# A change to a kernel

A Trainium2 kernel in raw Bass. Each change is traced through the code before it is run; then its result is given, and at the end why.

## The inputs

From the reference program:

~~~python
D_MODEL = 1024
BATCH = 1
SEQ = 512
DEPTH = 1
D_MIX = D_MODEL
CONV_CH = D_MIX // 2
CONV_WIDTH = 31
FOX_HEADS = 8
FOX_HEAD_DIM = 64
FOX_WIDTH = FOX_HEADS * FOX_HEAD_DIM
Q_BLOCK = 128
N_MEM = 256
MEM_HEADS = 4
MEM_HEAD_DIM = 128
MEM_INNER = MEM_HEADS * MEM_HEAD_DIM
D_FF = 4 * D_MODEL
EPS = 1e-6
NEG_INF = -1e30
IN_COLS = 2 * CONV_CH + 3 * FOX_WIDTH + FOX_HEADS
DEPTH_2 = 2
N_MIXERS = 2
N_MLA_LAYERS = (DEPTH_2 + 1) // N_MIXERS
N_HYENA_LAYERS = DEPTH_2 // N_MIXERS
MLA_HEADS = 8
QK_NOPE_DIM = 128
QK_ROPE_DIM = 64
V_HEAD_DIM = 128
Q_LORA_RANK = 384
KV_LORA_RANK = 256
MLA_IN_DIM = Q_LORA_RANK + KV_LORA_RANK + QK_ROPE_DIM
ROPE_THETA = 10000.0
HYENA_ORDER = 2
HYENA_EMB_DIM = 33
HYENA_FILTER_WIDTH = 64
HYENA_FAST_DECAY = 0.3
HYENA_SLOW_DECAY = 1.5
HYENA_TARGET = 1e-2
SHORT_CONV_WIDTH = 3
D_FF_2 = 2816
FFN_CONV_WIDTH = 3
NORM_EPS = 1e-5
RMS_EPS = 1e-6
DEEPNORM_ALPHA = (2.0 * DEPTH_2) ** 0.25
DEEPNORM_BETA = (8.0 * DEPTH_2) ** -0.25
def setup_inputs(seed=0):
    out = dict(first_inputs(seed))
    for name, value in second_inputs(seed + 1).items():
        if name != "x":
            out[name + "_2"] = value
    return out
def setup_inputs(seed=0):
    import zlib
    import numpy as np
    out = dict(_drawn_inputs(seed))
    spreads = {}
    factors = {'mla_g_q_2': 8.0,
     'mla_g_kv_2': 8.0,
     'hy_freq_2': 4.566,
     'hy_d_bias_2': 4.884,
     'ln1_b_2': 2.675}
    for name, (base, spread) in spreads.items():
        noise = np.random.default_rng([zlib.crc32(name.encode()), seed]).standard_normal(out[name].shape)
        drawn = base * np.exp(spread * noise) if base else spread * noise
        out[name] = __import__('jax').numpy.asarray(drawn.astype(out[name].dtype))
    for name, factor in factors.items():
        out[name] = (out[name] * factor).astype(out[name].dtype)
    return out
~~~

## The kernel

This version passes the check below. Parts that the changes do not touch are left out, as marked.

~~~python
from contextlib import ExitStack
import numpy as np
import concourse.bass as bass
from concourse import mybir
F = mybir.dt.float32
R = mybir.dt.float32r
I32 = mybir.dt.int32
ALU = mybir.AluOpType
ACT = mybir.ActivationFunctionType
AX = mybir.AxisListType.X
S = 512
D = 1024
ALPHA = float(np.float32((2.0 * 2) ** 0.25))
MAGIC = 12582912.0
# ... lines 15 to 18 left out
TURN = 6.283185
# ... lines 20 to 55 left out
CH = {}
# ... lines 57 to 62 left out
    def then_inc(self, sem, n):
        return self
QUIET = Quiet()
class Values:
# ... lines 67 to 70 left out
    def up(self, sem, *names, by=1):
        n = self.count[id(sem)] = self.count.get(id(sem), 0) + by
        for name in names:
            self.value[name] = (sem, n)
        return sem, by
    def now(self, sem):
        return sem, self.count.get(id(sem), 0)
    def at(self, *name):
        if not self.final:
            return None, 0
        return self.value[name]
class Lane:
    def __init__(self, eng):
        self.eng, self.passed = eng, {}
    def wait_ge(self, sem, value):
        if self.eng is None or self.passed.get(id(sem), 0) >= value:
            return
        self.eng.wait_ge(sem, value)
        self.passed[id(sem)] = value
    def mm(self, out, lhs, rhs, start, stop, shared=False):
        if self.eng is None:
            return QUIET
        if shared:
            return self.eng.matmul(out, lhs, rhs, start=start, stop=stop, skip_group_check=True)
        return self.eng.matmul(out, lhs, rhs, start=start, stop=stop)
# ... lines 96 to 101 left out
    def act(self, out, src, fn, scale=1.0, bias=0.0, total=None):
        if self.eng is None:
            return QUIET
        if total is not None:
            return self.eng.activation(out, src, fn, bias=bias, scale=scale, accum_out=total)
        if fn == ACT.Copy:
            return self.eng.activation(out, src, fn, scale=scale)
        return self.eng.activation(out, src, fn, scale=scale, bias=bias)
# ... lines 110 to 113 left out
    def ts(self, out, a, s1, s2, o1, o2=None):
        if self.eng is None:
            return QUIET
        if s2 is None:
            return self.eng.tensor_scalar(out, a, s1, None, o1)
        return self.eng.tensor_scalar(out, a, s1, s2, o1, o2)
    def stt(self, out, a, s, b, o1, o2):
        if self.eng is None:
            return QUIET
        return self.eng.scalar_tensor_tensor(out=out, in0=a, scalar=s, in1=b, op0=o1, op1=o2)
    def low(self, out, src, high):
        return self.tt(out, src, high.bitcast(F), ALU.subtract)
# ... lines 126 to 137 left out
        self.n, self.order, self.slot, self.before = n, [], {}, {}
# ... lines 139 to 141 left out
        self.before[name] = self.order[k - self.n] if k >= self.n else None
# ... lines 143 to 194 left out
def build(nc, t):
# ... lines 196 to 201 left out
    with es:
        psum = [es.enter_context(nc.psum_tensor(f"ps{i}", [128, 512], F)) for i in range(8)]
        acc, act_tile, dve_tile, pool_tile = sem("acc"), sem("act_tile"), sem("dve_tile"), sem("pool_tile")
# ... lines 205 to 215 left out
        V = Values()
        up, at, now = V.up, V.at, V.now
# ... lines 218 to 228 left out
        SM = sb("SM", 77, [128, 256])
        TMP = [sb(f"TMP{i}", 78 + 2 * i, [128, 512]) for i in range(6)]
# ... lines 231 to 238 left out
        H3H = sb("H3H", A + 112, [64, 512], R)
        H3L = sb("H3L", A + 114, [64, 512], R)
# ... lines 241 to 333 left out
        def bank(*group):
            return psum[bank_of[group]]
# ... lines 336 to 350 left out
        def tensor_program(pe):
            turn, held, tenant, begun = [0], set(), [None] * 8, set()
            def open_bank(*group, hold=False):
                while turn[0] % 8 in held:
                    turn[0] += 1
                i = turn[0] % 8
                turn[0] += 1
                if hold:
                    held.add(i)
                if tenant[i] is not None:
                    pe.wait_ge(*at("free", *tenant[i]))
                tenant[i] = group
                bank_of[group] = i
                return psum[i]
# ... lines 365 to 379 left out
            def column_sum(parts, nb=4):
                for group, ap, need, freed, done in parts:
                    ps = bank(*group) if group in begun else open_bank(*group, hold=True)
                    pe.wait_ge(*at(*need))
                    for b in range(nb):
                        ins = pe.mm(ps[:, b:b + 1], ap[:, blk(b)], ONE[:, 0:1], group not in begun and b == 0,
                                    done is not None, shared=True)
                    begun.add(group)
                    if freed and done:
                        ins.then_inc(*up(acc, ("tf", *freed), done))
                    elif freed:
                        ins.then_inc(*up(acc, ("tf", *freed)))
                    elif done:
                        ins.then_inc(*up(acc, done))
                    if done:
                        close(*group)
            def spread(*group, slot, nb=4):
                ps = open_bank(*group)
                pe.wait_ge(*at("col", *group))
                for b in range(nb):
                    ins = pe.mm(ps[:, blk(b)], SM[:, slot + b:slot + b + 1].to_broadcast([128, 128]), IDT[:],
                                b == 0, b == nb - 1, shared=True)
                ins.then_inc(*up(acc, group))
            def total(*group, ap, need):
                ps = open_bank(*group)
                pe.wait_ge(*at(*need))
                pe.mm(ps[:], ONE[:], ap, True, True).then_inc(*up(acc, group))
            def gemm(group, chunks, KT, MT, operand, need, after=None, between=None, base=0, head=True):
                def step(ps, m, k, wh, wl):
                    col = (k * MT + m) * 128
                    pe.wait_ge(*at(*need(k)))
                    return pe.mm3(ps[:], wh[:, col:col + 128], wl[:, col:col + 128], *operand(k), k == 0, k == KT - 1)
                for c, n in enumerate(chunks):
                    wh, wl = chunk(n)
                    if c == 0 and head:
                        ps = [open_bank(group, base + m, hold=True) for m in range(MT)]
                        for k in range(KT):
                            for m in range(MT):
                                ins = step(ps[m], m, k, wh, wl)
                                if k == KT - 1:
                                    ins.then_inc(*up(acc, (group, base + m), *[("w_used", n)] * (m == MT - 1)))
                                    if after:
                                        after(base + m)
                                    close(group, base + m)
                            if between and k < KT - 1:
                                between(k)
                    else:
                        for m in range(MT):
                            g = base + c * MT + m
                            ps = open_bank(group, g)
                            for k in range(KT):
                                ins = step(ps, m, k, wh, wl)
                            ins.then_inc(*up(acc, (group, g), *[("w_used", n)] * (m == MT - 1)))
                            if after:
                                after(g)
# ... lines 435 to 453 stand in the diff
                           True, True).then_inc(*up(acc, ("h", sgn, o, q, c)))
            def spectrum(n, o, kind, part, nm, between=None):
                wh, wl = chunk(n)
                for c in range(2):
                    for m in range(nm):
                        ps = open_bank("sp", o, kind, m, c)
# ... lines 460 to 466 left out
                        ins.then_inc(*up(acc, ("sp", o, kind, m, c), *last))
                        if between and m < 2:
                            between(c, m)
# ... lines 470 to 482 left out
            ps = open_bank("f")
            for k in range(8):
                pe.wait_ge(*at("hn", 0, k))
                ins = pe.mm3(ps[0:8, :], FH[:, 8 * k:8 * k + 8], FL[:, 8 * k:8 * k + 8], *feat(k), k == 0, k == 7)
            ins.then_inc(*up(acc, ("f",)))
            column_sum([(("xcol",), DG, ("xacc", 7), None, ("xcol",))])
            spread("rs", 0, slot=4)
            def turn_f(n):
                if n == 0:
                    ps = open_bank("ft_")
                    pe.wait_ge(*at("fs_"))
                    for b in range(4):
                        ins = pe.turn(ps[:, 8 * b:8 * b + 8], FZ[:, blk(b)], IDT[0:8, 0:8])
                    ins.then_inc(*up(acc, ("ft_",)))
                if n == 1:
                    ps = open_bank("eb")
                    pe.wait_ge(*at("e0"))
# ... lines 500 to 506 stand in the diff
            for k in range(4):
                ins = pe.mm(ps[0:8, 128 * k:512], SM[:, 128 + 8 * k:136 + 8 * k], DG[:, 0:512 - 128 * k], k == 0, k == 3)
            ins.then_inc(*up(acc, ("cum",)))
            gemm("ag", CH["win_ag"][2:4], 8, 2, feat, lambda k: ("hn", 0, k), base=4, head=False)
            vb = [open_bank("v", b) for b in range(4)]
            for c, n in enumerate(CH["win_v"]):
                wh, wl = chunk(n)
                for b in range(4):
# ... lines 515 to 518 left out
                    if c == 1:
                        ins.then_inc(*up(acc, ("v", b), *[("w_used", n)] * (b == 3)))
                if c == 0:
                    ins.then_inc(*up(acc, ("w_used", n)))
            def qk_tile(n):
# ... lines 524 to 526 left out
                ps = open_bank("qk", n)
                for k in range(8):
                    col = (2 * k + n % 2) * 128
                    ins = pe.mm3(ps[:], wh[:, col:col + 128], wl[:, col:col + 128], *feat(k), k == 0, k == 7)
                ins.then_inc(*up(acc, ("qk", n), *[("w_used", CH["win_qk"][n // 2])] * (n % 2)))
            def fox_s(h):
                pb, j, ab, g = 64 * (h % 2), h // 2, 32 * (h % 4), h // 4
                for i in range(4):
                    nk = 128 * (i + 1)
                    if i != 1:
                        open_bank("fs", h, max(i, 1))
                    ps = logits(h, i)
                    qs, hd = blk(i), slice(pb, pb + 64)
# ... lines 540 to 544 left out
                    pe.mm(ps, QA[ab:ab + 4, g, qs], KA[ab:ab + 4, g, 0:nk], False, False)
                    ins = pe.mm(ps[:, nk - 128:nk], IDR[:], MKR[:], False, True)
                    if i:
                        ins.then_inc(*up(acc, ("fs", h, i)))
            def fox_t(h):
                for j in range(4):
                    if j < 3:
                        ps = open_bank("ft", h, j)
# ... lines 553 to 556 left out
                    if j != 2:
                        ins.then_inc(*up(acc, ("ft", h, min(j, 2))))
            def fox_pv(h):
                ps = open_bank("fo", h)
                for j in range(4):
                    q = slice(TOFS[j] + 128 * j, TOFS[j] + 512)
# ... lines 563 to 566 left out
                ins.then_inc(*up(acc, ("fo", h)))
            def mem_k(c):
                n = CH["w_mk"][c]
                wh, wl = chunk(n)
                for m in range(2):
                    ps = open_bank("mk", 2 * c + m)
# ... lines 573 to 577 left out
                    ins.then_inc(*up(acc, ("mk", 2 * c + m), *[("w_used", n)] * m))
# ... lines 579 to 612 left out
            for c, n in enumerate(CH["w_mv"]):
                wh, wl = chunk(n)
                for b in range(2):
# ... lines 616 to 619 left out
                    if c == 1:
                        ins.then_inc(*up(acc, ("mv", b), *[("w_used", n)] * b))
                if c == 0:
                    ins.then_inc(*up(acc, ("w_used", n)))
            def mem_q(n):
# ... lines 625 to 627 left out
                for k in range(8):
                    col = (2 * k + n % 2) * 128
                    pe.wait_ge(*at("hn", 1, k))
                    ins = pe.mm3(ps[:], wh[:, col:col + 128], wl[:, col:col + 128], *feat(k), k == 0, k == 7)
                ins.then_inc(*up(acc, ("mq", n), *[("w_used", w)] * (n % 2)))
            def mem_s(h):
                for i in range(4):
# ... lines 635 to 637 left out
                    pe.mm3(ps[:, 0:256], QMH[:, h, blk(i)], QML[:, h, blk(i)], KMH[:, h, :], KML[:, h, :],
                           True, True).then_inc(*up(acc, ("ms_", h, i)))
            def mem_t(h):
                for j in range(2):
# ... lines 642 to 645 left out
                    ins.then_inc(*up(acc, ("mt", h, j)))
            def mem_pv(h):
# ... lines 648 to 652 left out
                ins.then_inc(*up(acc, ("mo", h)))
# ... lines 654 to 673 left out
            def down(group, chunks, after):
# ... lines 675 to 680 left out
                for c, n in enumerate(chunks[:-1]):
                    wh, wl = chunk(n)
                    for kk in range(2):
# ... lines 684 to 686 left out
                        ins.then_inc(*up(acc, (group, "used", k), *[("w_used", n)] * kk))
                wh, wl = chunk(chunks[-1])
                for m in range(8):
                    for kk in range(2):
                        ins = step(m, 2 * len(chunks) - 2 + kk, kk, wh, wl)
                    ins.then_inc(*up(acc, (group, m), *[("w_used", chunks[-1])] * (m == 7)))
# ... lines 693 to 707 left out
            def mla_uq(p):
                n = CH["uq"][p]
                wh, wl = chunk(n)
                for m in range(4):
# ... lines 712 to 717 left out
                    ins.then_inc(*up(acc, ("uq", p, m), *[("w_used", n)] * (m == 3)))
            def mla_k(p):
                wh, wl = chunk(CH["ukv"][p])
                for m in range(2):
# ... lines 722 to 727 left out
                    ins.then_inc(*up(acc, ("kn", p, m)))
            def mla_v(p):
                n = CH["ukv"][p]
                wh, wl = chunk(n)
                for b in range(4):
# ... lines 733 to 737 left out
                    ins.then_inc(*up(acc, ("v2", p, b), *[("w_used", n)] * (b == 3)))
            def mla_s(h):
                p, hh = h // 2, h % 2
                hd = slice(64 * hh, 64 * hh + 64)
                for i in range(4):
# ... lines 743 to 748 left out
                    pe.mm3(ps[:], QRH[hd, blk(i)], QRL[hd, blk(i)], KRH[hd, :], KRL[hd, :],
                           False, True).then_inc(*up(acc, ("ls", h, i)))
            def mla_t(h):
                for j in range(4):
# ... lines 753 to 756 left out
                    ins.then_inc(*up(acc, ("lt", h, j)))
            def mla_pv(h):
# ... lines 759 to 764 left out
                ins.then_inc(*up(acc, ("lo", h)))
# ... lines 766 to 795 left out
            def ffn(l):
                gemm(("fu", l), CH[f"up2_{l}"], 8, 2, feat, lambda k: ("hn", 4 if l == 0 else 6, k))
                down(("fd", l), CH[f"down2_{l}"], lambda n: after_deep(2 * l + 1, n, 2))
                deep_norm(2 * l + 1)
            gemm("lw", CH["mla_o"], 8, 2, feat, lambda k: ("lom", k), lambda n: after_deep(0, n, 1))
            deep_norm(0)
            ffn(0)
            def turn_z(o, j):
                ps = open_bank("tz", o, j)
# ... lines 805 to 807 left out
                ins.then_inc(*up(acc, ("tz", o, j), ("tf", "zt", o, j)))
# ... lines 809 to 811 left out
            gemm("hy", CH["hy_in"], 8, 2, feat, lambda k: ("hn", 5, k), after_hy)
            for o in range(2):
                n = CH["dft_z"][o]
                wh, wl = chunk(n)
                for m in range(4):
                    for part in range(2):
                        odd = 2 * (part ^ (m // 2))
                        for c in range(2):
                            ps = open_bank("zf", o, m, part, c)
# ... lines 821 to 826 left out
                            ins.then_inc(*up(acc, ("zf", o, m, part, c), *[("w_used", n)] * (m == 3 and part * c)))
                n = CH["dft_i"][o]
                pss = [open_bank("zi", o, m) for m in range(8)]
# ... lines 830 to 837 left out
                for k in range(4):
                    for m in range(8):
                        ins = istep(m, k)
                    ins.then_inc(*up(acc, ("y_used", o, k)))
                for m in range(8):
                    for k in range(4, 8):
                        ins = istep(m, k)
                    ins.then_inc(*up(acc, ("zi", o, m), *[("w_used", n)] * (m == 7)))
# ... lines 846 to 850 left out
            gemm("ho", CH["hy_o"], 8, 2, lambda k: (HYH[:, k, :], HYL[:, k, :]), lambda k: ("hz", k),
# ... lines 852 to 854 left out
        def scalar_program(act):
            done = [0]
            def weights(n):
                while done[0] <= min(n, len(CHUNKS) - 1):
                    i = done[0]
                    done[0] += 1
                    cols, s = CHUNKS[i][2], i % 2
                    act.wait_ge(*at("w_land", i))
                    if i >= 2:
                        act.wait_ge(*at("w_used", i - 2))
                    act.copy(WH[s][:, 0:cols], W32[s][:, 0:cols]).then_inc(*up(w_high, ("w_high", i)))
            def out(*names):
                return up(act_tile, *names)
            def high(dst, src, name, scale=1.0):
                act.copy(dst, src, scale).then_inc(*out((*name, "hi")))
# ... lines 870 to 878 stand in the diff
                if o == 1:
                    act.wait_ge(*at("h", sgn, 0, 3, 1))
                high(WPH[:, q:q + 512], filter_sum(sgn, o, c), ("wp", sgn, o, c))
            def h_high(sgn, o, c, rb):
                for q in (rb, 2 + rb):
                    act.wait_ge(*at("ht", sgn, o, q, c))
                    if o == 1:
                        act.wait_ge(*at("sp", 0, "s" if sgn else "c", 3, c))
                        if sgn == 0:
# ... lines 888 to 899 stand in the diff
            weights(0)
            h_high(0, 0, 0, 1)
            act.wait_ge(*at("idt"))
            act.copy(IDR[:], IDT[:])
            act.wait_ge(*at("mk"))
            act.copy(MKR[:], TMP[5][:, 0:128]).then_inc(*out(("mkr",)))
            h_high(0, 0, 1, 0)
            weights(1)
            act.wait_ge(*at("wf"))
            high(FH[:], F32[:], ("wfh",))
# ... lines 910 to 921 left out
            def x_high(k):
# ... lines 923 to 925 left out
                act.act(HH[:, k, :], X[:, k, :], ACT.Identity, par("g_mix_pre", k)).then_inc(*out(("hn", 0, k, "hi")))
# ... lines 927 to 952 left out
            def root(sums, slot, eps, nb=4):
                act.wait_ge(*at(*sums))
                act.act(SM[:, slot:slot + nb], bank(*sums)[:, 0:nb], ACT.Sqrt, 1.0, par(eps)).then_inc(
                    *out(("root", *sums), ("free", *sums)))
            def roots_next():
                act.act(SM[:, 255:256], par("one"), ACT.Sqrt)
            def scale_out(name):
                act.wait_ge(*at("rs", name))
                if name == 0:
                    act.wait_ge(*at("e010"))
                act.copy(RS[:], bank("rs", name)[:]).then_inc(*out(("rscale", name), ("free", "rs", name)))
            roots_next()
# ... lines 965 to 970 stand in the diff
            act.wait_ge(*now(act_tile))
            act.act(e1, e1, ACT.Exp, -1.0).then_inc(*out())
            act.wait_ge(*now(act_tile))
            act.act(e1, e1, ACT.Ln, 1.0, par("one")).then_inc(*out(("ln",)))
            def gate(j):
# ... lines 976 to 982 stand in the diff
            act.wait_ge(*at("cum"))
            high(CHI[:], bank("cum")[0:8, :], ("cum_",))
            act.wait_ge(*now(act_tile))
            act.copy(NHI[:], CHI[:].bitcast(F), -1.0).then_inc(*out(("nhi",)))
            act.wait_ge(*at("cum_"))
            act.copy(NLO[:], CLO[:].bitcast(F), -1.0).then_inc(*out(("nlo",)))
# ... lines 989 to 993 left out
            for b in range(4):
                act.wait_ge(*at("v", b))
                act.wait_ge(*at("inv", "xs"))
                act.act(VH[:, b, :], bank("v", b)[:], ACT.Identity, SM[:, 4 + b:5 + b]).then_inc(*out(("vv", b, "hi")))
            def qk_high(n):
# ... lines 999 to 1003 left out
                high((KH if n % 2 else QH)[:, n // 2, :], tmp("qk", n)[:], ("k" if n % 2 else "q", n // 2))
            def expo(group, dst, nk, scale, slot, *need):
# ... lines 1006 to 1009 left out
                act.act(dst, bank(*group)[:, 0:nk], ACT.Exp, scale, SM[:, slot + i:slot + i + 1],
                        SM[:, slot + 4 + i:slot + 5 + i]).then_inc(*out(("exp", *group), ("free", *group)))
            def fox_exp(h):
                for i in range(4):
# ... lines 1014 to 1021 left out
                    act.act(PP[:, POFS[i]:POFS[i] + 128 * (i + 1)], logits(h, i), ACT.Exp, 1.0, SM[:, s:s + 1],
                            SM[:, s + 4:s + 5]).then_inc(*out(("exp", "fs", h, i), *[("free", "fs", h, i)] * (i > 0)))
            def fox_norm(h):
                for i in range(4):
# ... lines 1026 to 1028 left out
                    act.act(p, p, ACT.Identity, SM[:, s:s + 1]).then_inc(*out(("pn", h, i)))
            def fox_turned(h):
                for j in range(3):
# ... lines 1032 to 1035 left out
                    high(PTH[:, q], bank("ft", h, j)[:, 0:q.stop - q.start], ("pt", h, j))
            def fox_high(h):
                hd = slice(64 * (h % 2), 64 * (h % 2) + 64)
                act.wait_ge(*at("fo", h))
                high(QH[hd, h // 2, :], bank("fo", h)[hd, :], ("cat", 4 + h // 2) if h % 2 else ("att", h))
            def mem_k_high(c):
                weights(CH["w_mk"][c] + 1)
                for m in range(2):
                    n = 2 * c + m
                    act.wait_ge(*at("mk", n))
                    high(KMH[:, n, :], bank("mk", n)[:, 0:256], ("km", n))
# ... lines 1047 to 1051 left out
            for h in range(8):
# ... lines 1053 to 1063 left out
                if h == 7:
                    for j in range(4):
# ... lines 1066 to 1068 left out
                        act.wait_ge(*now(act_tile))
# ... lines 1070 to 1095 left out
            def post(s, Y, g2, *need):
                for k in range(8):
# ... lines 1098 to 1102 left out
                    else:
                        act.act(HH[:, k, :], X[:, k, :], ACT.Identity, par(g2, k)).then_inc(*out(("hn", s, k, "hi")))
# ... lines 1105 to 1180 left out
            act.act(SN[:], ANG[:], ACT.Sin).then_inc(*out(("sine",)))
            act.act(AN2[:], ANG[:], ACT.Abs).then_inc(*out())
            act.wait_ge(*now(act_tile))
            act.act(CS[:], AN2[:], ACT.Sin, -1.0, par("halfpi")).then_inc(*out(("cosine",)))
# ... lines 1185 to 1274 left out
            def deep_norm(d, ahead, split=True):
                g, b = (("ln1_g0", "ln1_b0"), ("ln2_g0", "ln2_b0"), ("ln1_g1", "ln1_b1"), ("ln2_g1", "ln2_b1"))[d]
                act.wait_ge(*at("var", d))
                act.act(SM[:, 24:28], SM[:, 24:28], ACT.Sqrt, 1.0, par("eps5")).then_inc(*out(("sd", d)))
# ... lines 1279 to 1313 left out
            def z_high(o, j):
# ... lines 1315 to 1318 left out
                high(ZH[o][:, :, blk(j)], p3, ("zh", o, j))
# ... lines 1320 to 1327 left out
            def y_high(o, k):
# ... lines 1329 to 1334 left out
                else:
                    act.wait_ge(*at("zf", o, 3, 1, 1))
                high(YH[o][k % 4][:], YF[o][:, k, :], ("yh", o, k))
# ... lines 1338 to 1365 left out
        def vector_program(dve):
            taps = [0]
            def out(*names):
                return up(dve_tile, *names)
            def weights(n):
                cols, s = CHUNKS[n][2], n % 2
                h = cols // 2
                dve.wait_ge(*at("w_high", n))
                dve.low(WL[s][:, h:cols], W32[s][:, h:cols], WH[s][:, h:cols]).then_inc(*up(w_low2, ("w_low2", n)))
            def low(dst, src, hi, name, *names):
                dve.wait_ge(*at(*name, "hi"))
                dve.low(dst, src, hi).then_inc(*out(name, *names))
# ... lines 1378 to 1380 left out
            def inverse(sums, slot, names, nb=4):
                dve.wait_ge(*at("root", *sums))
                dve.recip(SM[:, slot + 4:slot + 4 + nb], SM[:, slot:slot + nb]).then_inc(*out(*names))
            dve.fill(ONE[:], 1.0).then_inc(*out(("ones",)))
            dve.wait_ge(*at("f1"))
            dve.ts(SM[0:64, 196:197], SM[0:64, 195:196], 1.0 / TWO_PI, None, ALU.mult).then_inc(*out())
            def reduce_angle(arg, P, *names):
                kq = TMP[4][0:P, :]
                dve.wait_ge(*now(dve_tile))
                dve.ts(kq, arg, 1.0 / TWO_PI, MAGIC, ALU.mult, ALU.add).then_inc(*out())
                dve.wait_ge(*now(dve_tile))
                dve.ts(kq, kq, MAGIC, None, ALU.subtract).then_inc(*out())
                for c in (C1, C2, C3):
                    dve.wait_ge(*now(dve_tile))
                    dve.stt(arg, kq, -c, arg, ALU.mult, ALU.add).then_inc(*out())
# ... lines 1396 to 1410 stand in the diff
                    return
                if c:
                    dve.wait_ge(*at("mkr"))
                if o:
                    dve.wait_ge(*at(f"e00{c}"))
                dve.wait_ge(*at("h", 0, o, 0, c))
                dve.cast(E0[c], bank("h", 0, o, 0, c)[0:1, :]).then_inc(*out(("first", o, c)))
            def h_decay(n):
                sgn, o, c, rb = UNITS[n]
                dve.wait_ge(*at("h", sgn, o, rb, c))
                dve.wait_ge(*at("dec"))
                dve.tt(TMP[n % 2][:], bank("h", sgn, o, rb, c)[:], DEC[:, rb, half(c)], ALU.mult).then_inc(*out())
            def h_mirror(n):
                sgn, o, c, rb = UNITS[n]
                b = bank("h", sgn, o, 2 + rb, c)
                dve.wait_ge(*at("h", sgn, o, 2 + rb, c))
                dve.tt(b[:], b[:], DEC[:, 2 + rb, half(c)], ALU.mult).then_inc(*out(("hd", n)))
            def h_sum(n):
                sgn, o, c, rb = UNITS[n]
                dve.wait_ge(*at("hd", n))
                dve.tt(bank("h", sgn, o, rb, c)[:], TMP[n % 2][:], bank("h", sgn, o, 2 + rb, c)[:], ALU.add).then_inc(
                    *out(("ht", sgn, o, rb, c)))
            def h_difference(n):
                sgn, o, c, rb = UNITS[n]
                b = bank("h", sgn, o, 2 + rb, c)
                dve.tt(b[:], TMP[n % 2][:], b[:], ALU.subtract).then_inc(
                    *out(("ht", sgn, o, 2 + rb, c), *[("tf", "fa", n % 2)] * (n >= 14)))
            def h_low(n, d):
                sgn, o, c, rb = UNITS[n]
                q = 2 * d + rb
                low(HPL[:, sgn, q, half(c)], bank("h", sgn, o, q, c)[:], HPH[:, sgn, q, half(c)],
# ... lines 1442 to 1448 stand in the diff
                if n < 16:
                    h_decay(n)
                if n:
                    h_low(n - 1, 1)
                if n < 16:
                    keep_first(n)
                    h_mirror(n)
# ... lines 1456 to 1458 left out
            for k in range(8):
                dve.wait_ge(*at("hn", 0, k, "hi"))
                dve.stt(HL[:, k, :], X[:, k, :], par("g_mix_pre", k), HH[:, k, :].bitcast(F), ALU.mult,
                        ALU.subtract).then_inc(*out(("hn", 0, k)))
# ... lines 1463 to 1473 left out
            for b in range(4):
                ins = dve.tt(SM[:, 32 + 8 * b:40 + 8 * b], bank("ft_")[:, 8 * b:8 * b + 8], bf, ALU.add)
# ... lines 1476 to 1478 left out
            dve.tt(SM[:, 232:248], bank("eb")[:, 0:16], PAR[:, db:db + 16], ALU.add).then_inc(
                *out(("bias",), ("free", "eb")))
            dve.wait_ge(*at("fz"))
            dve.ts(SM[:, 96:128], SM[:, 32:64], 0.0, None, ALU.min).then_inc(*out())
            dve.wait_ge(*now(dve_tile))
            dve.wait_ge(*at("ln"))
            dve.tt(SM[:, 128:160], SM[:, 96:128], SM[:, 64:96], ALU.subtract).then_inc(*out(("lf",)))
            def convolve(n, upto):
                while n and taps[0] < len(TAPS) and TAPS[taps[0]][0] <= upto:
# ... lines 1488 to 1491 left out
                    if w == 0:
# ... lines 1493 to 1498 left out
                        dve.ts(sums, U[:, j, 0:512], par("conv_w", 31 * j), par("conv_b", j), ALU.mult,
                               ALU.add).then_inc(*out(("tap", j, 0)))
                    elif w < 30:
                        dve.wait_ge(*at("tap", j, w - 1))
                        dve.stt(sums, U[:, j, w:w + 512], par("conv_w", 31 * j + w), sums, ALU.mult,
                                ALU.add).then_inc(*out(("tap", j, w)))
                    else:
                        dve.wait_ge(*at("tap", j, 29))
                        dve.stt(CO[:, j, :], U[:, j, 30:542], par("conv_w", 31 * j + 30), sums, ALU.mult,
                                ALU.add).then_inc(*out(("tap", j, 30), *[("free", "co", j % 2)] * (j > 1)))
            def gated(j):
                dve.wait_ge(*at("ag", 2 * j))
                dve.wait_ge(*at("rscale", 0))
                vacant("sg", j)
                dve.tt(tmp("sg", j)[:], bank("ag", 2 * j)[:], RS[:], ALU.mult).then_inc(
                    *out(("gz", j), ("free", "ag", 2 * j)))
                convolve(6, j - 1)
                dve.wait_ge(*at("ag", 2 * j + 1))
                dve.wait_ge(*at("sgm", j))
                dve.tt(U[:, j, 30:542], bank("ag", 2 * j + 1)[:], tmp("sg", j)[:], ALU.mult).then_inc(
                    *out(("u", j), ("free", "ag", 2 * j + 1), ("tf", "sg", j)))
# ... lines 1520 to 1522 left out
            low(CLO[:], bank("cum")[0:8, :], CHI[:], ("cum_",), ("free", "cum"))
# ... lines 1524 to 1527 left out
            for b in range(4):
                dve.wait_ge(*at("vv", b, "hi"))
                dve.stt(VL[:, b, :], bank("v", b)[:], SM[:, 4 + b:5 + b], VH[:, b, :].bitcast(F), ALU.mult,
                        ALU.subtract).then_inc(*out(("vv", b), ("free", "v", b)))
                convolve(2, 3)
            def qk_out(n):
# ... lines 1534 to 1538 left out
                dve.stt(tmp("qk", n)[:], bank("qk", n)[:], 1.0 if n % 2 else 0.125, RS[:], ALU.mult, ALU.mult).then_inc(
# ... lines 1540 to 1546 left out
            def maximum(group, nk, scale, slot):
# ... lines 1548 to 1551 left out
                dve.wait_ge(*now(dve_tile))
                dve.ts(mx, mx, scale, -1.0, ALU.mult, ALU.mult).then_inc(*out(("max", *group)))
                dve.wait_ge(*at("exp", *group))
                dve.recip(SM[:, slot + 8 + i:slot + 9 + i], SM[:, slot + 4 + i:slot + 5 + i]).then_inc(
                    *out(("rcp", *group)))
            def fox_max(h):
                s = 32 * (h % 2) + 160
                for i in range(4):
                    dve.wait_ge(*at("fs", h, max(i, 1)))
                    dve.rmax(SM[:, s + i:s + i + 1], logits(h, i)).then_inc(*out())
                    if i:
                        mx = SM[:, s + (0 if i == 1 else i):s + i + 1]
                        dve.wait_ge(*now(dve_tile))
                        dve.ts(mx, mx, -1.0, None, ALU.mult).then_inc(
                            *out(("max", "fs", h, i), *[("max", "fs", h, 0)] * (i == 1)))
            def fox_rcp(h):
                s = 32 * (h % 2) + 164
                dve.wait_ge(*at("exp", "fs", h, 3))
                dve.recip(SM[:, s + 4:s + 8], SM[:, s:s + 4]).then_inc(*out(("rcp", "fs", h)))
# ... lines 1571 to 1582 left out
            for h in range(8):
# ... lines 1584 to 1603 left out
                if h == 5:
                    dve.wait_ge(*at("cmu"))
                    for j in range(4):
                        dve.stt(CO[:, j, :], bank("cmu")[:], -1.0 / 512, CO[:, j, :], ALU.mult, ALU.add).then_inc(
# ... lines 1608 to 1620 left out
            def post(s, Y, g, g2):
                inverse(("ys", s), 8, [("col", "rps", s)])
                for k in range(10):
                    if k < 8:
                        dve.wait_ge(*at("rps", s))
                        dve.wait_ge(*at("y", s, k))
                        dve.stt(Y[:, k, :], Y[:, k, :], par(g, k), bank("rps", s)[:], ALU.mult, ALU.mult).then_inc(
# ... lines 1628 to 1631 left out
                    else:
                        j = k - 2
                        dve.wait_ge(*at("hn", s, j, "hi"))
                        if g2 is None:
                            dve.low(HL[:, j, :], X[:, j, :], HH[:, j, :]).then_inc(*out(("hn", s, j)))
                        else:
                            dve.stt(HL[:, j, :], X[:, j, :], par(g2, j), HH[:, j, :].bitcast(F), ALU.mult,
                                    ALU.subtract).then_inc(*out(("hn", s, j)))
            def add_squares(s, Y):
                for k in range(1, 8):
                    dve.wait_ge(*at("hsq", s, k))
                    if k > 1:
                        dve.wait_ge(*now(dve_tile))
# ... lines 1645 to 1651 left out
            def mem_soft(h):
                slot = 32 * (h % 2) + 160
                for i in range(4):
                    maximum(("ms_", h, i), 256, SM[:, 20 + i:21 + i], slot)
                    dve.wait_ge(*now(dve_tile))
                    dve.ts(PM[:, i, :], PM[:, i, :], SM[:, slot + 8 + i:slot + 9 + i], None, ALU.mult).then_inc(
# ... lines 1658 to 1662 left out
            dve.ts(SM[:, 20:24], SM[:, 4:8], MEM_SCALE, None, ALU.mult).then_inc(*out(("mscale",)))
# ... lines 1664 to 1679 left out
            for n in range(32):
# ... lines 1681 to 1685 left out
                dve.wait_ge(*now(dve_tile))
                dve.stt(MID[:, n, :], tm[:], 0.0, tm[:], ALU.max, ALU.mult).then_inc(
# ... lines 1688 to 1695 left out
            dve.wait_ge(*now(dve_tile))
            dve.ts(ANG[:], ANG[:], par("inv"), None, ALU.mult).then_inc(*out())
            reduce_angle(ANG[:], 128, ("angle",))
            dve.wait_ge(*at("sine"))
            dve.ts(SN[:], SN[:], par("sgn"), None, ALU.mult).then_inc(*out(("tab",)))
            def normed(name, group, k, src, g, hi, lo, ready, last):
                dve.wait_ge(*at(group))
                vacant(name, k)
                dve.stt(tmp(name, k)[:], src, par(g, k), bank(group)[:], ALU.mult, ALU.mult).then_inc(
# ... lines 1705 to 1711 left out
            def rope(a, b, t1, t2, freed, name, *names):
                dve.tt(t1, a, CS[:], ALU.mult).then_inc(*out())
                dve.tt(t2, b, SN[:], ALU.mult).then_inc(*out(freed))
                dve.wait_ge(*now(dve_tile))
# ... lines 1716 to 1744 left out
            def mla_soft(h):
                slot = 32 * (h % 2) + 160
                for i in range(4):
                    maximum(("ls", h, i), 512, MLA_SCALE, slot)
                    dve.wait_ge(*now(dve_tile))
                    dve.ts(PA[:, i, :], PA[:, i, :], SM[:, slot + 8 + i:slot + 9 + i], None, ALU.mult).then_inc(
# ... lines 1751 to 1773 left out
            def deep(d, group, n):
                dve.wait_ge(*at(group, n))
                dve.stt(X[:, n, :], X[:, n, :], ALPHA, bank(group, n)[:], ALU.mult, ALU.add).then_inc(
                    *out(("dx", d, n), ("free", group, n)))
                for k in {3: (0,), 4: (1, 2), 5: (3, 4), 6: (5, 6), 7: (7,)}.get(n, ()):
                    dve.wait_ge(*at("cen", d))
                    dve.wait_ge(*at("dx", d, k))
                    dve.stt(X[:, k, :], bank("cen", d)[:], -1.0 / 128, X[:, k, :], ALU.mult, ALU.add).then_inc(
                        *out(("cx", d, k), *[("free", "cen", d)] * (k == 7)))
            def deep_norm(d, split=True):
                mu, va, sq = SM[:, 12:16], SM[:, 24:28], SM[:, 28:32]
                dve.wait_ge(*at("ds", d))
                dve.ts(mu, bank("ds", d)[:, 0:4], 1.0 / D, None, ALU.mult).then_inc(*out(("col", "mu", d), ("free", "ds", d)))
                dve.wait_ge(*now(dve_tile))
                dve.tt(sq, mu, mu, ALU.mult).then_inc(*out())
                dve.wait_ge(*now(dve_tile))
                dve.wait_ge(*at("dq", d))
                dve.tt(va, bank("dq", d)[:, 0:4], sq, ALU.subtract).then_inc(*out(("var", d), ("free", "dq", d)))
                dve.wait_ge(*at("sd", d))
                dve.recip(SM[:, 20:24], va).then_inc(*out(("col", "rstd", d)))
                for k in range(9):
                    if k < 8:
                        dve.wait_ge(*at("mu", d))
                        dve.tt(X[:, k, :], X[:, k, :], bank("mu", d)[:], ALU.subtract).then_inc(
                            *out(*[("free", "mu", d)] * (k == 7)))
                        dve.wait_ge(*now(dve_tile))
# ... lines 1800 to 1805 left out
            def ffn(l):
                for n in range(44):
# ... lines 1808 to 1812 left out
                    dve.ts(o, q[:, 0:512], par(cw, 3 * j), None, ALU.mult).then_inc(*out())
                    dve.wait_ge(*now(dve_tile))
                    dve.stt(o, q[:, 1:513], par(cw, 3 * j + 1), o, ALU.mult, ALU.add).then_inc(*out())
                    dve.wait_ge(*now(dve_tile))
                    dve.stt(o, q[:, 2:514], par(cw, 3 * j + 2), o, ALU.mult, ALU.add).then_inc(
# ... lines 1818 to 1836 left out
            for n in range(24):
# ... lines 1838 to 1840 left out
                dve.ts(y[:], q[:, 0:512], par("w_short", 3 * n), None, ALU.mult).then_inc(*out())
                dve.wait_ge(*now(dve_tile))
                dve.stt(y[:], q[:, 1:513], par("w_short", 3 * n + 1), y[:], ALU.mult, ALU.add).then_inc(*out())
                dve.wait_ge(*now(dve_tile))
                w2 = par("w_short", 3 * n + 2)
                dve.stt(o[:, 0:256], q[:, 2:258], w2, y[:, 0:256], ALU.mult, ALU.add)
                dve.stt(o[:, 511:255:-1], q[:, 258:514], w2, y[:, 256:512], ALU.mult, ALU.add).then_inc(
# ... lines 1848 to 1850 left out
            def y_low(o, k):
                low(YL[o][k % 4][:], YF[o][:, k, :], YH[o][k % 4][:], ("yh", o, k))
            def hy_low(k):
                dve.wait_ge(*at("hz", k, "hi1"))
                dve.low(HYL[:, k, 0:256], VG[0][:, k, 0:256], HYH[:, k, 0:256])
                dve.wait_ge(*at("hz", k, "hi2"))
                dve.low(HYL[:, k, 256:512], VG[0][:, k, 511:255:-1], HYH[:, k, 256:512]).then_inc(*out(("hz", k)))
            for o in range(2):
                for m in range(4):
                    for c in range(2):
# ... lines 1861 to 1863 left out
                        pr, pi = bank("zf", o, m, 0, c), bank("zf", o, m, 1, c)
                        q = [tmp("q", o, m, c, i)[:] for i in range(4)]
                        dve.wait_ge(*at("kb", o, m))
                        dve.wait_ge(*at("zf", o, m, 0, c))
                        vacant("q", o, m, c, 0)
                        dve.tt(q[0], pr[:], kr, ALU.mult).then_inc(*out())
                        dve.wait_ge(*at("zf", o, m, 1, c))
# ... lines 1871 to 1873 left out
                        dve.tt(q[2], pr[:], ki, ALU.mult).then_inc(*out(("free", "zf", o, m, 0, c)))
# ... lines 1875 to 1877 left out
                        dve.tt(q[3], pi[:], kr2, ALU.mult).then_inc(
                            *out(("yi", o, m, c), ("free", "zf", o, m, 1, c), *[("kbu", o, m)] * c))
# ... lines 1880 to 1883 left out
                for m in range(8):
                    ps, db = bank("zi", o, m), SM[:, 232 + 8 * o + m:233 + 8 * o + m]
# ... lines 1886 to 1891 left out
                    dve.stt(v1, v1, db, ps[:, 0:256], ALU.mult, ALU.add).then_inc(*out())
                    dve.stt(v2, v2, db, ps[:, 0:256], ALU.mult, ALU.add).then_inc(*out())
                    dve.wait_ge(*now(dve_tile))
                    dve.tt(v1, v1, ps[:, 256:512], ALU.add).then_inc(*out())
                    dve.tt(v2, v2, ps[:, 256:512], ALU.subtract).then_inc(*out(("zv", o, m), ("free", "zi", o, m)))
                    if m % 2 == 0:
                        dve.wait_ge(*now(dve_tile))
# ... lines 1899 to 1916 left out
        def pool_program(pool):
            done = [0]
            def weights(n):
                while done[0] <= min(n, len(CHUNKS) - 1):
                    i = done[0]
                    done[0] += 1
                    cols, s = CHUNKS[i][2] // (2 if i in SHARED else 1), i % 2
                    pool.wait_ge(*at("w_high", i))
                    step = 512 if i in PIECES else cols
                    for q in range(0, cols, step):
                        p = slice(q, q + step)
                        ins = pool.low(WL[s][:, p], W32[s][:, p], WH[s][:, p])
                    ins.then_inc(*up(w_low, ("w_low", i)))
            def out(*names):
                return up(pool_tile, *names)
            def wp(sgn, o, c):
# ... lines 1933 to 1942 stand in the diff
                q = 1024 * sgn + 512 * c
                pool.wait_ge(*at("wp", sgn, o, c, "hi"))
                pool.low(WPL[:, q:q + 512], filter_sum(sgn, o, c), WPH[:, q:q + 512]).then_inc(
                    *out(("wp", sgn, o, c), *[("tf", "fw", c)] * (sgn and o)))
            wp(0, 0, 0)
            wp(0, 0, 1)
            wp_low(0, 0, 0)
# ... lines 1950 to 1957 left out
            pool.low(FL[:], F32[:], FH[:]).then_inc(*out(("wf_",)))
# ... lines 1959 to 2002 left out
            for k in range(8):
                pool.wait_ge(*at("hm", k, "hi"))
                pool.low(HML[:, k, :], tmp("mn", k)[:, 0:256], HMH[k]).then_inc(*out(("hm", k), ("tf", "mn", k)))
# ... lines 2006 to 2030 left out
            def deep_norm(d):
                for j in (0, 2, 4):
                    pool.wait_ge(*at("hn", 4 + d, j, "hi"))
                    pool.low(HL[:, j, :], X[:, j, :], HH[:, j, :]).then_inc(*out(("hn", 4 + d, j)))
# ... lines 2035 to 2055 left out
            def z_turn(o, j, *need):
# ... lines 2057 to 2060 left out
                pool.tt(tm[:, 256:512], a, b, ALU.subtract).then_inc(*out(("zs", o, j)))
# ... lines 2062 to 2066 left out
            for o in range(2):
                weights(CH["dft_z"][o] + 1)
                for m in range(4):
                    for c in range(2):
# ... lines 2071 to 2076 left out
                        pool.tt(YF[o][:, 2 * m, half(c)], q[0], q[1], ALU.subtract).then_inc(
# ... lines 2078 to 2099 left out
            def weights(*chunks):
                for n in chunks:
                    name, i, cols = CHUNKS[n]
                    if n >= 2:
                        sp.wait_ge(*at("w_high", n - 2))
                        sp.wait_ge(*at("w_low", n - 2))
                        if n - 2 in SHARED:
                            sp.wait_ge(*at("w_low2", n - 2))
                    sp.dma(W32[n % 2][:, 0:cols], t[name][i]).then_inc(*up(w_land[n % 2], ("w_land", n), by=16))
# ... lines 2109 to 2222 left out
def layout(v):
# ... lines 2224 to 2265 left out
        up = v["ffn_w_up_2"][l]
# ... lines 2267 to 2291 left out
    zf = np.concatenate([ln, np.cos(fr * w), -np.sin(fr * w)], 1)[times]
# ... lines 2293 to 2305 left out
    def feat(x):
# ... lines 2307 to 2354 left out
~~~

## The check

Each version is built for the chip and then run in the instruction-level simulator with its race detector on. The run must end, and the outputs must be finite and agree with the reference within bounds. A version can fail by a data race, a semaphore race, a deadlock, NaN or inf, wrong values, a read of memory that it has not written, or a refusal by the build. The simulator fills memory that was never written with NaN and refuses most reads of bytes that still belong to an earlier tile.

## Change 1, to the kernel above

~~~diff
--- before.py
+++ after.py
@@ -435,19 +435,21 @@
             def feat(k):
                 return HH[:, k, :], HL[:, k, :]
             for l in range(3):
-                ps = open_bank("mlp", l)
-                pe.wait_ge(*at("f1"))
-                if l == 0:
-                    pe.wait_ge(*at("zf"))
-                    lhs, rhs = SM[0:33, 0:64], TMP[1][0:33, :]
-                else:
-                    pe.wait_ge(*at("sin", l - 1))
-                    lhs, rhs = SM[0:64, 64 * l:64 * l + 64], TMP[0 if l == 1 else 3][0:64, :]
-                pe.mm(ps[0:64, :], lhs, rhs, True, True).then_inc(*up(acc, ("mlp", l)))
+                for c in range(2):
+                    p = slice(256 * c, 256 * c + 256)
+                    ps = open_bank("mlp", l, c)
+                    pe.wait_ge(*at("f1"))
+                    if l == 0:
+                        pe.wait_ge(*at("zf"))
+                        lhs, rhs = SM[0:33, 0:64], TMP[1][0:33, p]
+                    else:
+                        pe.wait_ge(*at("sin", l - 1, c))
+                        lhs, rhs = SM[0:64, 64 * l:64 * l + 64], TMP[0 if l == 1 else 3][0:64, p]
+                    pe.mm(ps[0:64, 0:256], lhs, rhs, True, True).then_inc(*up(acc, ("mlp", l, c)))
             def make_h(sgn, o, c, rb):
                 for q in (rb, 2 + rb):
                     ps = open_bank("h", sgn, o, q, c)
-                    pe.wait_ge(*at("fh3"))
+                    pe.wait_ge(*at("fh3", q // 2))
                     pe.wait_ge(*at("wp", sgn, o, c))
                     w = 1024 * sgn + 512 * c
                     pe.mm3(ps[:], H3H[:, blk(q)], H3L[:, blk(q)], WPH[:, w:w + 512], WPL[:, w:w + 512],
@@ -500,7 +502,7 @@
                     pe.turn(ps[:, 0:16], EB[:], IDT[0:16, 0:16]).then_inc(*up(acc, ("eb",)))
             reserve("co", 0)
             reserve("co", 1)
-            gemm("ag", CH["win_ag"][0:2], 8, 2, feat, lambda k: ("hn", 0, k), turn_f)
+            gemm("ag", CH["win_ag"][0:2], 8, 2, feat, lambda k: ("hn", 0, k), between=turn_f)
             ps = open_bank("cum")
             pe.wait_ge(*at("lf"))
             pe.wait_ge(*at("tri"))
@@ -870,9 +872,10 @@
             act.wait_ge(*at("ones"))
             act.act(SM[64:128, 255:256], ONE[64:128, 0:1], ACT.Sin)
             def sine(l):
-                a = TMP[3 if l == 1 else 0][0:64, :]
-                act.wait_ge(*at("arg", l))
-                act.act(a, a, ACT.Sin, -TURN).then_inc(*out(("sin", l)))
+                for c in range(2):
+                    a = TMP[3 if l == 1 else 0][0:64, 256 * c:256 * c + 256]
+                    act.wait_ge(*at("arg", l, c))
+                    act.act(a, a, ACT.Sin, -TURN).then_inc(*out(("sin", l, c)))
             def wp_high(sgn, o, c):
                 q = 1024 * sgn + 512 * c
                 act.wait_ge(*at("wpt", sgn, o, c))
@@ -888,12 +891,14 @@
                             act.wait_ge(*at("sp", 0, "x", 0, c))
                     high(HPH[:, sgn, q, half(c)], bank("h", sgn, o, q, c)[:], ("hp", sgn, o, q, c))
             sine(0)
+            sine(1)
             wp_high(0, 0, 0)
-            sine(1)
+            sine(2)
+            for c in range(2):
+                p = slice(256 * c, 256 * c + 256)
+                act.wait_ge(*at("sin", 2, c))
+                high(H3H[:, p], TMP[0][0:64, p], ("fh3", c))
             wp_high(0, 0, 1)
-            sine(2)
-            act.wait_ge(*at("sin", 2))
-            high(H3H[:], TMP[0][0:64, :], ("fh3",))
             wp_high(1, 0, 0)
             wp_high(1, 0, 1)
             h_high(0, 0, 0, 0)
@@ -965,6 +970,7 @@
             weights(2)
             root(("xcol",), 0, "eps6")
             scale_out(0)
+            weights(3)
             z, e1 = SM[:, 32:64], SM[:, 64:96]
             act.wait_ge(*at("fz"))
             act.act(e1, z, ACT.Abs).then_inc(*out())
@@ -976,7 +982,6 @@
                 act.wait_ge(*at("gz", j))
                 g = tmp("sg", j)[:]
                 act.act(g, g, ACT.Sigmoid).then_inc(*out(("sig", j)))
-            weights(3)
             gate(0)
             weights(4)
             gate(1)
@@ -1396,15 +1401,17 @@
                 dve.wait_ge(*now(dve_tile))
                 dve.ts(arg, arg, PI_IN, -PI_IN, ALU.min, ALU.max).then_inc(*out(*names))
             def layer(l):
-                arg, kq = TMP[3 if l == 1 else 0][0:64, :], TMP[4][0:64, :]
-                dve.wait_ge(*now(dve_tile))
-                dve.wait_ge(*at("mlp", l))
-                dve.ts(arg, bank("mlp", l)[0:64, :], SM[0:64, 192 + l:193 + l], SM[0:64, 196:197], ALU.add,
-                       ALU.mult).then_inc(*out(("free", "mlp", l)))
-                dve.wait_ge(*now(dve_tile))
-                dve.ts(kq, arg, MAGIC, None, ALU.add).then_inc(*out())
-                dve.wait_ge(*now(dve_tile))
-                dve.stt(arg, kq, MAGIC, arg, ALU.subtract, ALU.subtract).then_inc(*out(("arg", l)))
+                for c in range(2):
+                    p = slice(256 * c, 256 * c + 256)
+                    arg, kq = bank("mlp", l, c)[0:64, 0:256], TMP[4][0:64, p]
+                    dve.wait_ge(*now(dve_tile))
+                    dve.wait_ge(*at("mlp", l, c))
+                    dve.ts(arg, arg, SM[0:64, 192 + l:193 + l], SM[0:64, 196:197], ALU.add, ALU.mult).then_inc(*out())
+                    dve.wait_ge(*now(dve_tile))
+                    dve.ts(kq, arg, MAGIC, None, ALU.add).then_inc(*out())
+                    dve.wait_ge(*now(dve_tile))
+                    dve.stt(TMP[3 if l == 1 else 0][0:64, p], kq, MAGIC, arg, ALU.subtract, ALU.subtract).then_inc(
+                        *out(("arg", l, c), ("free", "mlp", l, c)))
             def keep_first(n):
                 sgn, o, c, rb = UNITS[n]
                 if sgn or rb:
@@ -1442,7 +1449,9 @@
                     ("hp", sgn, o, q, c), ("free", "h", sgn, o, q, c))
             for l in range(3):
                 layer(l)
-            low(H3L[:], TMP[0][0:64, :], H3H[:], ("fh3",))
+            for c in range(2):
+                p = slice(256 * c, 256 * c + 256)
+                low(H3L[:, p], TMP[0][0:64, p], H3H[:, p], ("fh3", c))
             for n in range(17):
                 if n:
                     h_low(n - 1, 0)
@@ -1933,10 +1942,10 @@
                 c0 = 2048 * o + 512 * c
                 pool.wait_ge(*at("fw"))
                 if o:
-                    pool.wait_ge(*at("fh3"))
+                    pool.wait_ge(*at("fh3", 1))
                     pool.wait_ge(*at("wp", 1 - sgn, sgn, c))
                 if (sgn, o, c) == (1, 0, 1):
-                    pool.wait_ge(*at("mlp", 2))
+                    pool.wait_ge(*at("mlp", 2, 1))
                 pool.tt(filter_sum(sgn, o, c), FW[:, c0:c0 + 512], FW[:, c0 + 1024:c0 + 1536],
                         ALU.subtract if sgn else ALU.add).then_inc(*out(("wpt", sgn, o, c)))
             def wp_low(sgn, o, c):
~~~

### Trace

1. The hunks, in order.
 - PE MLP: each layer's one 512-column matmul becomes two of 256 columns, in banks ("mlp", l, 0) and ("mlp", l, 1). `make_h` waits `("fh3", q // 2)`.
 - PE gemm "ag": `turn_f` goes from `after` to `between`, which moves the ft_ and eb transposes.
 - ACT `sine`: two halves of TMP[0]/TMP[3], names ("sin", l, c).
 - ACT order: sine(1) before wp_high(0,0,0); sine(2) and the two H3H halves before wp_high(0,0,1).
 - ACT `weights(3)`: from before gate(0) to before the fz work.
 - DVE `layer`: halves; the intermediate argument now sits in PSUM, kq in TMP[4], the result in TMP.
 - DVE H3L: two halves.
 - Pool: waits become ("fh3", 1) and ("mlp", 2, 1).

2. MLP first trips. At l=0, c=0 PE takes turn 0, waits f1 and zf, and writes `ps[0:64, 0:256]` from TMP[1][0:33, 0:256]. At c=1 it takes turn 1 with columns 256:512. DVE c=0 waits ("mlp",0,0), then `dve.ts(arg, arg, ...)` reads and writes bank 0 in place. Does PE's c=1 write collide there? It goes to bank 1, and the PSUM collision rule is per bank and quadrant, so no. VectorE may write fp32 to PSUM, and each of the three operations has at most one PSUM tensor input: the last has kq in SBUF and arg in PSUM. Operands all start at partition 0.

3. Arithmetic. The old last line gave (kq-MAGIC)-arg into arg; the new one gives the same into `TMP[3 if l == 1 else 0][0:64, p]`. Each RAW, ts to ts and ts to stt, has `dve.wait_ge(*now(dve_tile))` between. The first ts also waits `now`, covering SM 196. The values are unchanged.

4. Buffers over the layers.
 - l=0 result in TMP[0] half c; ACT waits ("arg",0,c), takes the sine in place and increments ("sin",0,c). PE l=1 reads the same half after ("sin",0,c).
 - l=1 goes to TMP[3], and PE l=2 reads TMP[3].
 - l=2 overwrites TMP[0] half 0 after ("mlp",2,0). Could mlp(1,1) still be reading TMP[0]? Matmuls complete in program order and it was issued before mlp(2,0), so it is done.
 - kq halves are disjoint for c=0 and 1, and reuse at the next l waits `now`.

5. Banks. Six opens replace three, so the first 8 turns are mlp 00,01,10,11,20,21 and two h. The third h opens bank 0 and waits ("free","mlp",0,0), incremented by the stt that is the last reader of that bank. The key has the same form as `tenant[i] = group`. Every later bank shifts by 3 modulo 8; the eight-turn distances and the skipping of held banks are relative, so the reuse pattern stays the same. `reserve` is left out.

6. Order cycles. ACT: sine(0), sine(1), wp_high(0,0,0), sine(2). sine(1) needs DVE layer 1, which needs mlp(1,c), which needs sin(0,c). None needs wp. sine(2) likewise needs only mlp(2,c). Pool's wp(1,0,1) waits mlp(2,1), upstream of which are sine(0) and sine(1), not wp_high. wp_low(0,0,0) waits a high that ACT reaches without Pool work beyond wpt(0,0,0). No cycle in the printed lines.

7. H3. `high(..., ("fh3", c))` names ("fh3",c,"hi"); `low` waits exactly that and names ("fh3",c). `make_h` q=0,1 reads columns 0:256, half 0; q=2,3 reads 256:512, half 1. The index is right. Pool's ("fh3",1) is the later DVE increment, so it implies half 0 as well. ("mlp",2,1) is likewise the later PE read of TMP[3].

8. Does weakening fh3 for q=0 expose something? `h_decay(0)` writes all of TMP[0] and waits only h(...,rb,...) and dec. If unit 0 has rb=0, that h needs only ("fh3",0). The DVE low for half 1, reading TMP[0][0:64, 256:512], is no longer covered by a semaphore. ACT's read of that half is covered: the low itself waited ("fh3",1,"hi"), and the low is ahead of h_decay on DVE. What remains is a same-engine write after read. The Trainium skill's VectorE page says the next op does not start until the pipe empties unless it is not held, and warns only of read-after-write; its PSUM page calls the queue strict FIFO. The later writer cannot overtake reads streamed by the earlier one, so the data stay right. In the kernel, `h_sum(n)` reads bank 2+rb, and `h_difference(n)` rewrites it with no wait of its own; the sum must come first to be correct, though the calls are in omitted lines. This residue is the main uncertainty: a detector that wants a semaphore even here would report a race.

9. `between=turn_f`. In the head chunk, `between(k)` runs for k=0..6; k=0 opens ft_ and waits fs_, k=1 opens eb and waits e0, and 2..6 do nothing. Formerly both ran at k=7. Opening order stays ag0, ag1, ft_, eb with both ag banks held, so nothing lands in an accumulating bank.
 - Can fs_ depend on a later gemm matmul? Its producer is omitted, and it plausibly needs ACT's root and rscale, which stand behind `weights(2)`, waiting w_used 0. If chunk 0 were win_ag[0], whose w_used comes at k=7, this would hang.
 - `h_high` at o=1 waits ("sp",0,...), and DVE completes all units before the hn lows, so the o=0 spectra and their chunks precede the ag gemm. Chunk 0 is thus most likely a spectrum chunk, already used.
 - ACT's later calls agree: `weights(4)`, needing w_used 2, stands between gate(0) and gate(1), which suits chunk 2 as win_ag[0].
 - e0 derives from the filter work by its name; its producer is omitted.

10. `weights(3)` earlier. It waits w_land 3 and w_used 1. With chunk 1 a spectrum chunk these are already on the way. WH[1] is overwritten only after w_used 1. fz now comes from the early ft_, and ln follows; neither feeds w_used 1. Moving the conversion earlier helps win_ag[1] and drops no wait.

11. Other waits. No printed reader keeps the old names ("mlp", l), ("sin", l), ("arg", l) or ("fh3",). The eb read by DVE still waits in omitted lines; only its arrival is earlier.

12. Weighing. Values, names, bank frees and halves are consistent. The riskiest accesses are h_decay(0)'s write of TMP[0] behind the half-1 H3L low, closed by in-order VectorE execution after `low` has waited ("fh3",1,"hi"), and the fs_ wait inside the gemm, supported by the chunk order. A hang through omitted fs_ or e0 producers, or a race report on that write, would be next. The forecast is a pass.

Verdict before the run: it passes the check (chance of passing: 84 in 100).

### Result

The version failed with a data race.

~~~text
RaceCondition: Single-core race (core 0)
WRITE(TMP0_62) without proper synchronization with prior op READ(TMP0_62) which is DVE instruction #22, but this WRITE is only synchronized with DVE instructions through #21.
Prior Instruction I-3878 : DVE TensorTensor wait:S[act_tile]>=9 out=[dt.float32r@H3L_75_set+256:[[512, 64], [1, 256]]] in=[dt.float32@TMP0_62_set+256:[[512, 64], [1, 256]], dt.float32@H3H_74_set+256:[[512, 64], [1, 256]]] op=AluOpType.subtract  update:S[dve_tile]++1
Current Instruction I-3881 : DVE TensorTensor wait:S[c_dec]>=16 out=[dt.float32@TMP0_62_set:[[512, 128], [1, 512]]] in=[dt.float32@ps6_set:[[512, 128], [1, 512]], dt.float32@DEC_73_set:[[4096, 128], [1, 512]]] op=AluOpType.mult  update:S[dve_tile]++1
~~~

## Trying a fix

Step 8 named this write after read and wrongly trusted queue order: I-3878, DVE #22, is the half-1 H3L low; I-3881 is `h_decay(0)`, covered only through #21 because `make_h` waits `("fh3", 0)`. VectorE must wait for `("fh3", 1)` before overwriting TMP[0].

~~~diff
--- before.py
+++ after.py
@@ -1453,4 +1453,5 @@
                 p = slice(256 * c, 256 * c + 256)
                 low(H3L[:, p], TMP[0][0:64, p], H3H[:, p], ("fh3", c))
+            dve.wait_ge(*at("fh3", 1))
             for n in range(17):
                 if n:
~~~

The wait counts the increment of the half-1 low itself, so `h_decay(0)` comes after both reads of TMP[0]. That low needs only ACT's second H3H half, which does not depend on the units, so no cycle appears. The split of `make_h` stays. No count or space changes. The remaining risk is a hidden fault behind the first: the earlier `turn_f`, whose `fs_` and `e0` producers are left out, or the earlier `weights(3)`. Chance of passing: 85 in 100.

The patched version passed the check.

The pass confirms that the printed wait supplies the missing order; on a chip the patched version was not run. It cures the fault without more order than needed: `h_decay(0)` is the first work of the unit loop on VectorE. Given up is only letting that write follow the half-1 `low` without its completion. The split `make_h` waits and `between=turn_f` stay.

## Why change 1 failed

The race detector's message gives the rule for this pair: the write must be ordered after the earlier read of the same bytes, even on one engine. Before the change, one DVE `low` over all 512 columns set `("fh3",)`. Any h matmul that had waited for it therefore proved, through PE, that the read of `TMP[0]` had finished.

The Trainium skill calls the VectorE queue strict FIFO and measures same-engine read-after-write without a semaphore as unsafe. The pair here is a write after a read, and the message reports the missing order, not wrong data.

The trace in hindsight. Step 8 closed the pair with "The later writer cannot overtake reads streamed by the earlier one, so the data stay right." Queue order was taken as enough, and step 12 repeats it with "closed by in-order VectorE execution". The detector asks for proof that the earlier read has completed, and issue order does not give that proof. The step also leaned on the pipe emptying "unless it is not held". All operands of the two operations start in quadrant 0, so the held model gives no reason for a hold here and that support fails.

The code itself spaces dependent DVE operations with `dve.wait_ge(*now(dve_tile))`. The count would have settled the question: ones 1, the SM 196 scale 2, three layers of 2 × 3 operations up to 20, then the H3L halves 21 and 22. The step called this the main uncertainty and said that a strict detector would report a race, yet the trace forecast a pass. Its precedent from `h_sum` and `h_difference` does not settle this pair: the lines that call them are left out, and `h_difference` itself reads the bank that it rewrites, while `h_decay(0)` does not read `TMP[0]`.

The hang through `fs_` or `e0` weighed in steps 9 and 12 was not met: the patched version keeps `between=turn_f` and passed. The bank count in step 5 is right: ps6 is the first h bank.

To carry over. When one completion name is split into halves, list every later read or write that relied on the whole, directly or through another engine, and count which increment its remaining waits prove. A same-engine write after a read of the same bytes can need that proof for this checker.
